# A change to a kernel

A Trainium2 kernel in raw Bass. Each change is traced through the code before it is run; then its result is given, and at the end why.

## The inputs

From the reference program:

~~~python
D_MODEL = 1024
BATCH = 1
SEQ = 256
DEPTH = 2
CTX_LEN = 256
GRID_W = 64
Q_BLOCK = 128
ROPE_THETA = 10000.0
EPS = 1e-6
MLA_HEADS = 6
MLA_Q_RANK = 256
MLA_KV_RANK = 128
MLA_NOPE = 64
MLA_ROPE = 32
MLA_V = 64
MLA_WIDTH = MLA_HEADS * MLA_V
GQA_HEADS = 6
GQA_KV_HEADS = 2
GQA_HEAD_DIM = 64
GQA_WIDTH = GQA_HEADS * GQA_HEAD_DIM
CONV_CH = 256
CONV_K = 31
MIX_WIDTH = MLA_WIDTH + GQA_WIDTH + CONV_CH
L_MLA_KV = 0
L_MLA_KR = L_MLA_KV + MLA_KV_RANK
L_GQA_K = L_MLA_KR + MLA_ROPE
L_GQA_V = L_GQA_K + GQA_KV_HEADS * GQA_HEAD_DIM
KV_COLS = L_GQA_V + GQA_KV_HEADS * GQA_HEAD_DIM
OFF_MLA_Q = 0
OFF_KV = OFF_MLA_Q + MLA_Q_RANK
OFF_GQA_Q = OFF_KV + KV_COLS
OFF_CONV = OFF_GQA_Q + GQA_WIDTH
OFF_GATE = OFF_CONV + 2 * CONV_CH
IN_COLS = OFF_GATE + MIX_WIDTH
N_MIXERS = 3
DA_HEADS = 8
DA_HEAD_DIM = 64
DA_V_DIM = 2 * DA_HEAD_DIM
ROPE_F = DA_HEAD_DIM // 4
FN_GROUPS = 8
FN_GROUP_DIM = D_MODEL // FN_GROUPS
HY_ORDER = 2
HY_EMB = 33
HY_BANDS = (HY_EMB - 1) // 2
def setup_inputs(seed=0):
    out = dict(first_inputs(seed))
    for name, value in second_inputs(seed + 1).items():
        if name != "x":
            out[name + "_2"] = value
    return out
def setup_inputs(seed=0):
    import zlib
    import numpy as np
    out = dict(_drawn_inputs(seed))
    spreads = {}
    factors = {'ctx': 3.001,
     'norm_w': 5.288,
     'b_mod': 4.539,
     'mla_q_norm': 7.526,
     'mla_kv_norm': 8.0,
     'gqa_q_norm': 8.0,
     'gqa_k_norm': 8.0,
     'conv_dw_b': 8.0,
     'conv_ln_w': 8.0,
     'conv_ln_b': 8.0,
     'conv_pw_b': 8.0,
     'norm1_g_2': 8.0,
     'norm2_g_2': 3.69,
     'attn_lq1_2': 5.543,
     'attn_lk1_2': 8.0,
     'attn_subln_g_2': 8.0,
     'fnet_b_o_2': 7.095,
     'final_g_2': 2.839}
    for name, (base, spread) in spreads.items():
        noise = np.random.default_rng([zlib.crc32(name.encode()), seed]).standard_normal(out[name].shape)
        drawn = base * np.exp(spread * noise) if base else spread * noise
        out[name] = __import__('jax').numpy.asarray(drawn.astype(out[name].dtype))
    for name, factor in factors.items():
        out[name] = (out[name] * factor).astype(out[name].dtype)
    return out
~~~

## The kernel

This version passes the check below. Parts that the changes do not touch are left out, as marked.

~~~python
from contextlib import ExitStack
import math
import numpy as np
import concourse.bass as bass
from concourse import mybir
F32 = mybir.dt.float32
F32R = mybir.dt.float32r
I32 = mybir.dt.int32
U32 = mybir.dt.uint32
ALU = mybir.AluOpType
ACT = mybir.ActivationFunctionType
AX_X = mybir.AxisListType.X
P = 128
D = 1024
KT = D // P
LAT = 256
TOK = 512
# ... lines 18 to 25 left out
ROW = LAT + 2 * PAD
# ... lines 27 to 29 left out
D_FF = 3584
FF_TILES = D_FF // P
EXPERTS = 8
SLOTS = 128
OVER = 3
FAR = 4096.0
LAM_INIT = 0.8 - 0.6 * math.exp(0.0)
SLOT = 4096
RING = 4
FRONT_RING = 3
MOE_RING = 7
HALF = SLOT // 2
HI_RING = 3
# ... lines 43 to 49 stand in the diff
FIRST = [(0, 0), (0, 1)]
FILL = [[(0, 2), (1, 0), (1, 1)], [(1, 2), (2, 0), (2, 1)], [(2, 4), (2, 5), (3, 0), (3, 1), (3, 2)]]
NORM_FILL = {2: [(2, 2)], 3: [(2, 3)], 4: [(3, 3)], 5: [(3, 4)], 6: [(3, 5)]}
def constant_table():
    t = np.zeros((P, T_ALL), np.float32)
    t[:, T_ID:T_ID + P] = np.eye(P)
    t[:, T_ONES:T_ONES + P] = 1.0
    i = np.arange(P)
    def rotation(n, half):
        r = np.zeros((n, n), np.float32)
        for m in range(n):
            if m % (2 * half) < half:
# ... lines 62 to 78 left out
    a = 2 * np.pi * np.outer(i, i) / P
    t[:, T_DFT:T_DFT + P], t[:, T_DFT + P:T_DFT + 2 * P] = np.cos(a), np.sin(a)
    tok = np.arange(LAT)
    b = 2 * np.pi * (np.outer(tok, tok) % LAT) / LAT
    norm = 1.0 / math.sqrt(LAT * P)
    for h in range(2):
        t[:, T_DFTC + h * LAT:T_DFTC + (h + 1) * LAT] = norm * np.cos(b[h * P:(h + 1) * P])
        t[:, T_DFTS + h * LAT:T_DFTS + (h + 1) * LAT] = -norm * np.sin(b[h * P:(h + 1) * P])
    t[:, T_IOTA:T_IOTA + 256] = np.arange(256)
    t[:, T_UPPER:T_UPPER + P] = (i[:, None] < i[None, :])
    for j in range(EXPERTS):
        t[:, T_SEL + j] = i % 32 == j
# ... lines 91 to 96 stand in the diff
    def __init__(self):
        self.g = 0
    def next(self):
        b, n = self.g % 8, self.g // 8
        self.g += 1
        return b, n
    def skip(self, n):
        self.g += n
def weight_chunks(a):
    def cols(w, c0, c1):
        return [(w[:, c0:c1].rearrange("(k p) n -> p k n", p=P), c1 - c0, 0)]
    def mods(parts):
# ... lines 109 to 134 left out
def build(nc, a, table, out, dumps=None):
    chunks = weight_chunks(a)
    index = {}
    for i, (name, _) in enumerate(chunks):
# ... lines 139 to 144 left out
    for i, (_, parts) in enumerate(chunks):
# ... lines 146 to 150 left out
    with ExitStack() as ctx:
        def sb(name, shape, dt=F32):
            return ctx.enter_context(nc.sbuf_tensor(name, shape, dt))
        def sem(name):
            return ctx.enter_context(nc.semaphore(name))
# ... lines 156 to 160 left out
        ring_r, H_r, modrow_r, scratch_r = [sb(name, shape, F32R) for name, shape in (
            ("ring_r", [P, RING * SLOT]), ("H_r", [P, KT * TOK]), ("modrow_r", [P, KT, P]), ("scratch_r", [P, S_SCRATCH]))]
        X_r = sb("X_r", [P, KT, TOK], F32R)
        tab = sb("tab", [P, T_ALL])
        vec = sb("vec", [P, KT, 32])
        svec = sb("svec", [P, 32])
        taps = sb("taps", [P, 2, 2 * CONV_K])
        mod = [sb(f"mod{m}", [P, (24, 24, 48, 48)[m], 2]) for m in range(4)]
        cond = sb("cond", [P, 2, KT, 34])
        root = sb("root", [P, 4, 48])
        scale_col = sb("scale_col", [P, KT, 2])
        router = sb("router", [P, KT, 32])
        lqk = sb("lqk", [64, 4])
        lprod = sb("lprod", [64, 2])
        lexp = sb("lexp", [P, 2])
        nlam = sb("nlam", [P, 1])
        subg = sb("subg", [P, 1])
        ssq = sb("ssq", [P, 4, 2 * DA_HEADS])
        nmax = sb("nmax", [P, 2, 2])
        rsum = sb("rsum", [P, 2, 2])
        rinv = sb("rinv", [P, 4, 2])
        def view(off, *shape, memory=scratch):
            n = int(np.prod(shape))
            assert off + n <= S_SCRATCH, (off, shape)
            v = memory[:, off:off + n]
            if len(shape) == 2:
                return v.rearrange("p (a b) -> p a b", a=shape[0])
            if len(shape) == 3:
                return v.rearrange("p (a b c) -> p a b c", a=shape[0], b=shape[1])
            return v
        xin = view(0, 4, D)
        rows = view(4096, D)
# ... lines 193 to 206 left out
        UP_FLAT = view(14848, 4 * ROW)
# ... lines 208 to 217 left out
        XIN2 = view(3072, 2, D)
        Q2 = view(0, DA_HEADS, TOK)
        K2 = view(4096, DA_HEADS, TOK)
        V2 = view(8192, 4, D)
# ... lines 222 to 226 left out
        HID = view(0, FF_TILES, LAT)
        SI2 = view(FF_TILES * LAT, 2, LAT)
        HID_HI = view(FF_TILES * LAT + 2 * LAT, FF_TILES, LAT, memory=scratch_r)
        HID_LO = view(0, FF_TILES, LAT, memory=scratch_r)
        FF_PARTS = (2 * FF_TILES + 2) * LAT
        HN_LO = H_r[:, :].rearrange("p (k t) -> p k t", k=KT)[:, :, 0:LAT]
        HN_HI = H_r[:, :].rearrange("p (k t) -> p k t", k=KT)[:, :, LAT:TOK]
        FG = view(12288, KT, 2, LAT)
        M0 = (MOE_RING - RING) * SLOT
        H2T = view(M0, 2, D)
        HE = view(M0 + 2048, KT, SLOTS, memory=scratch_r)
        HE_LO = modrow_r[:, :, :]
# ... lines 239 to 244 stand in the diff
        HT_LO = view(M0 + 5376, 2, 4, SLOTS, memory=scratch_r)
        Y_HI, Y_LO = X_r[:, 0:4, LAT:TOK], X_r[:, 4:8, LAT:TOK]
        HI_PARTS = [H_r[:, 0:HALF], H_r[:, HALF:2 * HALF], view(M0 + 6400, HALF, memory=scratch_r)]
        R0 = M0 + 6400 + HALF
        LG = view(R0, 2, 8)
        MX = view(R0 + 16, 2, 8)
        IXF = view(R0 + 48, 2, 8)
        OH1 = view(R0 + 64, 2, 8)
        OH2 = view(R0 + 80, 2, 8)
        MASK = view(R0 + 96, 2, 8)
        GW = view(R0 + 112, 2, 8)
        DIF = view(R0 + 128, 2)
# ... lines 257 to 265 left out
        IXU = sb("IXU", [P, 2, 8], U32)
        LIST = sb("LIST", [1, 32], I32)
        bank = [ctx.enter_context(nc.psum_tensor(f"bank{b}", [P, 512], F32)) for b in range(8)]
        ident = tab[:, T_ID:T_ID + P]
        ones = tab[:, T_ONES:T_ONES + P]
        rot = tab[:, T_ROT:T_ROT + P]
        rot32 = tab[64:96, T_ROT32:T_ROT32 + 32]
        cos, sin = tab[:, T_COS:T_COS + LAT], tab[:, T_SIN:T_SIN + LAT]
        cos32, sin32 = tab[64:96, T_COS32:T_COS32 + LAT], tab[64:96, T_SIN32:T_SIN32 + LAT]
        bank_ready = [sem(f"bank_ready{b}") for b in range(8)]
        bank_taken = [sem(f"bank_taken{b}") for b in range(8)]
        pass_ready = [sem(f"pass_ready{b}") for b in range(8)]
        pass_taken = [sem(f"pass_taken{b}") for b in range(8)]
# ... lines 279 to 292 left out
        squares_ready = sem("squares_ready")
# ... lines 294 to 307 left out
        conv_sq = sem("conv_sq")
        conv_act = sem("conv_act")
        lam_in = sem("lam_in")
        heads_seed = sem("heads_seed")
        heads_scaled = sem("heads_scaled")
        diff_ready = sem("diff_ready")
        expdiff_ready = sem("expdiff_ready")
        mask_ready = sem("mask_ready")
        sel_ready = sem("sel_ready")
        list_ready = sem("list_ready")
        pick_ready = sem("pick_ready")
        hi_ready = sem("hi_ready")
# ... lines 320 to 325 stand in the diff
        final_scaled = sem("final_scaled")
        stored = sem("stored")
        block = ctx.enter_context(nc.Block())
        def queries(l):
            return TOK if l == 0 else LAT
        def streams(n):
            return [(s, s * LAT, (s + 1) * LAT) for s in range(n // LAT)]
        def attention_steps(units, fill, rope=0):
            sent = 0
            for s in range(units + 3):
                if s < units:
                    yield "scores", s
# ... lines 338 to 351 left out
                    yield "mod first", fill[sent]
                    sent += 1
            assert sent == len(fill)
            yield "mod second", fill[-1]
        def unit1(l, u):
            per = 4 if l == 0 else 2
            stream = u % per // 2
            return (3, 4, 5, 0, 1, 2)[u // per], stream, u % 2, (TOK, LAT)[stream]
        def norm_params(i):
            return [(TOK, 0, 1, 0, R_NORM), (TOK, 1, 1, 0, R_NORM + 1), (LAT, None, None, None, R_FINAL),
                    (TOK, 2, 1, 0, R_N1), (LAT, 2, 4, 3, R_N2), (LAT, 3, 1, 0, R_N1 + 1),
                    (LAT, 3, 4, 3, R_N2 + 1), (LAT, None, None, None, R_FINAL2)][i]
        def squares(i):
            if i == 5:
                return H[:, :, LAT:TOK]
            return view(6144 if i in (1, 2) else 10752 if i < 5 else 12288, KT, TOK)
        def layer_specs(l):
            nq = queries(l)
            return [([SQ[0][:, 0:nq], SQ[1][:, 0:nq]], 1, 1, nq), ([SQ[2]], 2, 1, TOK),
                    ([SQ[3]], 3, 2, TOK)] + [([SQ[4 + j][:, 0:nq]], 3, 2, nq) for j in range(3)]
        def conv_specs(l):
            nq = queries(l)
            return [([CONV_SQ[:, c, 0:nq] for c in range(2)], 1, 1, nq)]
        TAPS = [(10, 10, 10, 10, 5, 10, 7), (3, 14, 16, 6, 4, 8, 11)]
        def spec_columns(specs):
            at, c = [], 0
            for _, _, nb, n in specs:
                at.append(c)
                c += nb * (n // P)
            return at, c
        def moe_order():
# ... lines 383 to 389 left out
        def moe_source(kind, e, i):
            w = a[f"moe_{kind}_2"][0]
            if kind == "w2":
                return w[bass.ds(e, 1), 512 * i:512 * i + 512, :].rearrange("e (k p) n -> p (e k) n", p=P)
            return w[bass.ds(e, 1), :, 512 * i:512 * i + 512].rearrange("e (k p) n -> p (e k) n", p=P)
# ... lines 395 to 399 left out
        FF_HALVES = [(f"{w}.{c}", half) for c in range(FF_CHUNKS) for half in range(2) for w in ("w1", "w3")]
        FF_HALVES += [(f"w2.{m}", half) for m in range(KT) for half in range(2)]
        def ff_half(n, memory):
            name, half = FF_HALVES[n]
            s0 = slots[index[name][0]] * SLOT
            if name.startswith("w2"):
                rows = FF_TILES // 2
                return memory[:, s0 + rows * P * half:s0 + rows * P * (half + 1)].rearrange("p (k n) -> p k n", k=rows)
            return memory[:, s0:s0 + SLOT].rearrange("p (k n) -> p k n", k=KT)[:, :, 2 * P * half:2 * P * half + 2 * P]
        def ff_high(n):
            rows, width = (FF_TILES // 2, P) if FF_HALVES[n][0].startswith("w2") else (KT, 2 * P)
            return view(FF_PARTS + n % HI_RING * HALF, rows, width, memory=scratch_r)
# ... lines 412 to 427 left out
        def high1(n):
            name, l, c0, c1 = HALVES1[n]
            rows, width = (4, 512) if c0 is None else (KT, c1 - c0)
            o = FRONT_RING * SLOT + n % 2 * HALF
            return ring_r[:, o:o + rows * width].rearrange("p (k n) -> p k n", k=rows)
# ... lines 433 to 443 left out
            return half_slot(h, ring_r, scratch_r)
        def moe_events():
            events, split = [], 0
            for c, (kind, i) in enumerate(moe_order()):
                while split < min(2 * c + HI_RING + 1, HALVES):
                    events.append(("split", split))
                    split += 1
                    if split == HI_RING:
                        events.append(("gates", 0))
                if kind == "w1":
                    events.append(("silu", i))
                    if i:
# ... lines 456 to 468 stand in the diff
            (R_NORM, a["norm_w"]), (R_N1, a["norm1_g_2"]), (R_N2, a["norm2_g_2"]), (R_FB, a["fnet_b_o_2"]),
            (R_FINAL, row(a["final_norm_w"])), (R_FINAL2, row(a["final_g_2"])),
            (R_C, a["c"]), (R_C + 1, row(a["c_ctx"])), (R_C + 2, a["c_2"]), (R_C + 3, row(a["c_ctx_2"])),
            (R_BMOD, a["b_mod"].rearrange("l (r d) -> (l r) d", d=D)),
            (R_ADA, a["ada_b_2"].rearrange("l (r d) -> (l r) d", d=D)))]
        small_loads += [(srows[r:r + src.shape[0], :], src) for r, src in (
            (S_MQ, a["mla_q_norm"].rearrange("l (r d) -> (l r) d", d=P)), (S_MKV, a["mla_kv_norm"]),
            (S_DWB, a["conv_dw_b"].rearrange("l (r d) -> (l r) d", d=P)),
            (S_LNW, a["conv_ln_w"].rearrange("l (r d) -> (l r) d", d=P)),
            (S_LNB, a["conv_ln_b"].rearrange("l (r d) -> (l r) d", d=P)),
            (S_PWB, a["conv_pw_b"].rearrange("l (r d) -> (l r) d", d=P)),
            (S_SUB, a["attn_subln_g_2"]))]
# ... lines 481 to 484 left out
        late_loads = [(router[:, :, 0:EXPERTS], a["moe_router_2"][0].rearrange("(k p) e -> p k e", p=P))]
# ... lines 486 to 490 left out
        def _(sp):
            sp.dma_start(xin[:, 0:2, :], a["x"][0].rearrange("(t p) d -> p t d", p=P)).then_inc(x_landed, 16)
            sp.dma_start(xin[:, 2:4, :], a["ctx"][0].rearrange("(t p) d -> p t d", p=P)).then_inc(x_landed, 16)
            for i, (_, parts) in enumerate(chunks):
# ... lines 495 to 499 left out
                if i == len(FIRST) * 2 + 1:
                    sp.dma_start(tab[:, T_FRONT:T_ALL], table[:, T_FRONT:T_ALL]).then_inc(table_rest_landed, 16)
# ... lines 502 to 510 left out
                    sp.wait_ge(weights_used[s], it * 3 + (used_base[s] + c // MOE_RING))
                    sp.dma_start(moe_slot(s, kind), moe_source(kind, e, i)).then_inc(weights_landed[s], 16)
            with sp.Fori(0, EXPERTS) as e:
                pass_loads(e, e)
            sp.wait_ge(list_ready, 1)
            extra = sp.value_load(LIST[0:1, 13:14], min_val=0, max_val=OVER)
            with sp.If(extra > 0):
                with sp.Fori(0, extra) as r:
                    expert = sp.value_load(LIST[0:1, bass.ds(r + EXPERTS, 1)], min_val=0, max_val=EXPERTS - 1)
                    pass_loads(expert, r + EXPERTS)
                sp.nop()
        turn_log = {}
        @block.gpsimd
# ... lines 524 to 530 stand in the diff
            taken_chunks = [0]
            release = []
            counts = {"h": 0, "h hi": 0, "sums": 0, "roots": 0, "mixed": 0, "half": 0}
            def product(out_, w, x_, first, last):
                m = nc.tensor.matmul(out_, w, x_, start=first, stop=last)
                if release and not last:
                    m.then_inc(release.pop(0), 1)
                return m
            def split_product(out_, w, x_, first, last):
                product(out_, w[0], x_[0], first, False)
                product(out_, w[0], x_[1], False, False)
                return product(out_, w[1], x_[0], False, last)
            def start():
# ... lines 544 to 561 left out
            def transposes(parts):
                b, _ = start()
                for dst, src, n in parts(bank[b]):
                    m = nc.tensor.transpose(dst, src, ident[0:n, 0:n])
# ... lines 566 to 582 left out
            def mod_pair(what, mp):
# ... lines 584 to 586 left out
                else:
# ... lines 588 to 590 left out
                    for j in range(4):
                        last = nc.tensor.matmul(bank[b][:, 4 * j:4 * j + 4], modrow[:, 0, P * j:P * j + P],
                                                tab[:, T_SEL:T_SEL + 4], start=True, stop=True)
# ... lines 594 to 596 left out
            def norm_sums(i):
# ... lines 598 to 601 left out
                for tt in range(n_tok // P):
                    last = nc.tensor.matmul(bank[b][:, tt:tt + 1], squares(i)[:, KT - 1, P * tt:P * tt + P],
                                            tab[:, T_RED:T_RED + 1], start=True, stop=True)
# ... lines 605 to 618 left out
            def spread_roots(specs):
                counts["roots"] += 1
                pe.wait_ge(root_ready, counts["roots"])
                for c0, (_, _, nb, n) in zip(spec_columns(specs)[0], specs):
                    b, _ = start()
                    for tt in range(n // P):
                        for h in range(nb):
                            c, m = c0 + nb * tt + h, P // nb
                            last = nc.tensor.matmul(bank[b][m * h:m * h + m, P * tt:P * tt + P],
                                                    root[:, 3, c:c + 1].broadcast_to([P, m]), ident,
                                                    start=True, stop=True)
                    last.then_inc(bank_ready[b], 1)
            def sums_of_squares(specs):
                b, _ = start()
                for c0, (tiles, red, nb, n) in zip(spec_columns(specs)[0], specs):
                    for tt in range(n // P):
                        for k, sq in enumerate(tiles):
                            last = product(bank[b][:, c0 + nb * tt:c0 + nb * tt + nb], sq[:, P * tt:P * tt + P],
                                           tab[:, T_RED + red:T_RED + red + nb], k == 0, k == len(tiles) - 1)
# ... lines 638 to 657 left out
            def half_columns(name, tiles, rows=range(KT), high_at=None, low_at=None):
# ... lines 659 to 663 left out
                for b, (width, x_hi, x_lo) in zip(turns, tiles):
                    out_ = bank[b][0:width, 0:x_hi(0).shape[-1]]
                    for i, k in enumerate(rows):
# ... lines 667 to 672 left out
                for b, out_, c, width, x_hi, x_lo in outs:
                    for k in rows:
                        product(out_, lo[:, k, c:c + width], x_hi(k), False, False)
                    for i, k in enumerate(rows):
# ... lines 677 to 684 left out
            def layer1(l):
# ... lines 686 to 748 left out
                for what, u in attention_steps((24, 12)[l], FILL[l], 3):
# ... lines 750 to 782 left out
                    elif what == "transposes":
# ... lines 784 to 790 left out
                    else:
                        b, _ = start()
                        pe.wait_ge(prob_ready, 24 * l + u + 1)
                        for i in range(2):
                            nc.tensor.matmul(bank[b][64 * i:64 * i + 64, P:2 * P],
                                             rinv[:, u % 4, i:i + 1].broadcast_to([P, 64]), ident,
# ... lines 797 to 814 left out
                for h in range(4):
                    half_columns(f"out{h // 2}",
                                 [(P, lambda k: H_HI[:, k, 0:nq], lambda k: GATE_LO[:, k, 0:nq])] * 2,
                                 rows=heads,
# ... lines 819 to 823 left out
            transposes(lambda bk: [(bk[:, 32 * k:32 * k + R_ALL], rows[0:R_ALL, P * k:P * k + P], R_ALL)
# ... lines 825 to 884 left out
            group([(tab[0:64, T_ONES:T_ONES + P], lprod[:, :])], lambda bk: bk[:, 0:2])
# ... lines 886 to 889 left out
            for what, u in attention_steps(2 * DA_HEADS, FILL[2]):
# ... lines 891 to 893 left out
                elif what == "scores":
# ... lines 895 to 899 left out
                elif what == "transposes":
# ... lines 901 to 904 left out
                elif what == "values":
# ... lines 906 to 958 left out
            for g in range(KT):
# ... lines 960 to 962 left out
                for tt in range(2):
                    last = product(bank[b][:, LAT * tt:LAT * tt + LAT], H[:, g, P * tt:P * tt + P],
                                   tab[:, T_DFT:T_DFT + 2 * P], True, True)
                last.then_inc(bank_ready[b], 1)
            for g in range(KT):
                pe.wait_ge(bank_taken[f_turns[g][0]], f_turns[g][1] + 1)
                group([(FG[:, g, tt, P * part:P * part + P],
                        tab[:, (T_DFTC, T_DFTS)[part] + LAT * tt:(T_DFTC, T_DFTS)[part] + LAT * tt + LAT])
# ... lines 971 to 989 left out
            for tt in range(2):
                group([(HIDDEN[:, P * tt:P * tt + P], tab[:, T_SEL:T_SEL + EXPERTS])], lambda bk: bk[:, 0:EXPERTS])
# ... lines 992 to 996 left out
            upper = tab[:, T_UPPER:T_UPPER + P]
            group([(upper, MASK[:, 0, :])], lambda bk: bk[:, 0:EXPERTS])
            group([(ones, MASK[:, 0, :]), (upper, MASK[:, 1, :])], lambda bk: bk[:, 0:EXPERTS])
            group([(MASK[:, tt, :], tab[:, T_ONES:T_ONES + 1]) for tt in range(2)], lambda bk: bk[0:EXPERTS, 0:1])
            g = t.g - 1
            pe.wait_ge(bank_taken[g % 8], g // 8 + 1)
            group([(tab[0:EXPERTS, T_UPPER:T_UPPER + EXPERTS], OVR[0:EXPERTS, :])], lambda bk: bk[0:EXPERTS, 0:1])
            pe.wait_ge(sel_ready, 1)
            b, _ = start()
            nc.tensor.matmul(bank[b][0:1, 0:OVER], tab[0:EXPERTS, T_PART:T_PART + 1], SELR[0:EXPERTS, :],
                             start=True, stop=True)
            nc.tensor.matmul(bank[b][0:1, 3:4], tab[0:EXPERTS, T_ONES:T_ONES + 1], OVR[0:EXPERTS, :],
                             start=True, stop=True).then_inc(bank_ready[b], 1)
            for g in range(t.g - 8, t.g):
                pe.wait_ge(bank_taken[g % 8], g // 8 + 1)
            for b in range(8):
                pe.sem_inc(pass_taken[b], 1)
            for _ in range(HI_RING):
                pe.sem_inc(hi_used, 1)
# ... lines 1016 to 1024 stand in the diff
                            f = P * (4 * half + k)
                            last = product(bank[5 + half][:, P * k:P * k + P], H2T[:, tt, f:f + P],
# ... lines 1027 to 1032 stand in the diff
                    h, _, kind, i, _ = next(halves)
                    assert (kind, i) == (kind_, i_)
                    k = 2 if kind == "w2" else 4
                    hi, lo = [x_.rearrange("p (k n) -> p k n", k=k) for x_ in (HI_PARTS[h % HI_RING], low_half(h))]
                    pe.wait_ge(hi_ready, j * HALVES + (SPLIT_BEFORE + h + 1))
                    for bank_ in ((3, 4) if by_bank else (None,)):
                        these = [q for q in parts if bank_ in (None, q[0])]
                        for b, x_, (row, c0), first in these:
                            product(bank[b][:, :], x_[0], hi[:, row, c0:c0 + 512], first, False)
                            product(bank[b][:, :], x_[1], hi[:, row, c0:c0 + 512], False, False)
                        pe.wait_ge(lo_ready, j * HALVES + (SPLIT_BEFORE + h + 1))
                        for n_, (b, x_, (row, c0), _) in enumerate(these):
                            ends = last and b not in [q[0] for q in these[n_ + 1:]]
                            m = product(bank[b][:, :], x_[0], lo[:, row, c0:c0 + 512], False, ends)
                            if ends:
                                m.then_inc(pass_ready[b], 1)
# ... lines 1049 to 1056 left out
                pe.wait_ge(pass_taken[7], j + 1)
                for tt in range(2):
                    nc.tensor.transpose(bank[7][:, P * tt:P * tt + P], PICK[:, 0, tt, :], ident)
                for tt in range(2):
                    last = nc.tensor.matmul(bank[7][:, LAT:LAT + 1], PICK[:, 1, tt, :], tab[:, T_ONES:T_ONES + 1],
                                            start=tt == 0, stop=tt == 1)
                last.then_inc(pass_ready[7], 1)
                pe.wait_ge(pass_taken[5], j + 2)
                pe.wait_ge(pass_taken[6], j + 2)
                for i in range(FF_CHUNKS + 1):
                    if i < FF_CHUNKS:
                        pe.wait_ge(pass_taken[0], j * 7 + (i + 1))
                        up(0, "w1", i)
                    if i:
                        pe.wait_ge(pass_taken[1], j * 8 + (i + 1))
                        pe.wait_ge(pass_taken[2], j * 8 + i)
                        for q in range(4):
                            last = nc.tensor.transpose(bank[2][:, P * q:P * q + P], HIDDEN[:, P * q:P * q + P], ident)
                        last.then_inc(pass_ready[2], 1)
                    if i < FF_CHUNKS:
# ... lines 1077 to 1083 stand in the diff
                            pe.wait_ge(pass_taken[3], j * 2 + 1)
                            pe.wait_ge(pass_taken[4], j * 2 + 1)
                        for wh in range(2):
                            half_products("w2", i - 1, [
                                (3 + half, [x_[:, (i - 1) % 2, 2 * wh + q, :] for x_ in (HT, HT_LO)],
                                 (q, 512 * half), i == 1 and wh == 0 and q == 0)
# ... lines 1090 to 1096 stand in the diff
                    if b in (1, 2):
                        pe.wait_ge(pass_taken[b], j * per + use)
                    for kk in range(2):
                        out_ = bank[b][:, LAT * kk:LAT * kk + LAT]
                        product(out_, Y_HI[:, n, P * kk:P * kk + P], PLACE, True, False)
                        last = product(out_, Y_LO[:, n, P * kk:P * kk + P], PLACE, False, True)
                    last.then_inc(pass_ready[b], 1)
                assert not release
            norm(7)
            scaled_turn = t.g - 1
            for i in range(4):
                tt, half = i // 2, i % 2
# ... lines 1109 to 1116 left out
        def _(act):
# ... lines 1118 to 1124 left out
            act.dma_start(tab[:, 0:T_FRONT], table[:, 0:T_FRONT]).then_inc(table_landed, 16)
# ... lines 1126 to 1141 left out
            def seed(columns):
                b, n = t.next()
                act.wait_ge(bank_ready[b], n + 1)
                nc.scalar.activation(root[:, 1, 0:columns], bank[b][:, 0:columns], ACT.Abs_reciprocal_sqrt,
                                     bias=tab[:, T_EPS:T_EPS + 1]).then_inc(seed_ready, 1)
# ... lines 1147 to 1205 left out
            def layer1(l):
# ... lines 1207 to 1278 left out
                for what, u in attention_steps((24, 12)[l], FILL[l], 3):
                    if what.startswith("mod"):
                        mod_step(what, u)
                    elif what == "scores":
                        score_turns[u] = [t.next(), t.next()]
                    elif what == "rope":
                        t.skip(1)
                    elif what == "exps":
# ... lines 1287 to 1292 left out
                    elif what == "transposes":
# ... lines 1294 to 1300 left out
                    elif what == "values":
# ... lines 1302 to 1359 left out
            for what, u in attention_steps(2 * DA_HEADS, FILL[2]):
                if what.startswith("mod"):
                    mod_step(what, u)
                elif what == "scores":
                    score_turns[u] = [t.next(), t.next()]
                elif what == "exps":
# ... lines 1366 to 1370 left out
                elif what == "transposes":
                    b, n = t.next()
                    take(ACT.Copy, PT2[:, u % 2, :, :], bank[b][:, :].rearrange("p (k q) -> p k q", k=4), b, n)
                elif what == "values":
# ... lines 1375 to 1381 left out
            nc.scalar.activation(ssq[:, 1, :], ssq[:, 0, :], ACT.Abs_reciprocal_sqrt, scale=1.0 / P,
                                 bias=tab[:, T_EPS:T_EPS + 1]).then_inc(heads_seed, 1)
# ... lines 1384 to 1392 left out
            for n, (name, half) in enumerate(FF_HALVES):
# ... lines 1394 to 1400 left out
                elif name.startswith("w3"):
# ... lines 1402 to 1405 left out
                elif half:
# ... lines 1407 to 1418 left out
                if g % 2 == 0:
                    take(ACT.Copy, H[:, g, 0:LAT], bank[b][:, 0:LAT], b, n)
            norm(6, x_tiles())
            b, n = t.next()
            take(ACT.Copy, HIDDEN[:, 0:LAT], bank[b][:, 0:LAT], b, n)
            t.skip(2)
            for i in range(4):
                b, n = t.next()
                take(ACT.Copy, H2T[:, i // 2, 512 * (i % 2):512 * (i % 2) + 512], bank[b][:, :], b, n)
                if i == 1:
                    act.wait_ge(diff_ready, 1)
                    nc.scalar.activation(EXD, DIF, ACT.Exp).then_inc(expdiff_ready, 1)
# ... lines 1431 to 1438 stand in the diff
                                         ACT.Copy).then_inc(tokens_hi_ready, 1)
            tokens_high(1)
            with act.Fori(0, passes) as j:
                for what, i in moe_events():
                    if what == "split":
                        if i % 2 == 0:
                            s, turn = moe_slots[i // 2 % MOE_RING], i // 2 // MOE_RING
                            act.wait_ge(weights_landed[s], j * 48 + (landed_base[s] + 16 * (turn + 1)))
                        act.wait_ge(hi_used, j * HALVES + (SPLIT_BEFORE + i + 1))
# ... lines 1448 to 1454 stand in the diff
                        nc.scalar.activation(SIL, bank[0][:, :], ACT.Silu).then_inc(pass_taken[0], 1)
                    elif what == "hidden":
                        act.wait_ge(pass_ready[2], j * 8 + (i + 1))
                        nc.scalar.activation(HT[:, i % 2, :, :],
                                             bank[2][:, :].rearrange("p (k s) -> p k s", k=4),
                                             ACT.Copy).then_inc(hidden_hi_ready, 1)
                for half in range(2):
                    act.wait_ge(pass_ready[3 + half], j * 2 + 1)
# ... lines 1463 to 1469 stand in the diff
                b, n = t.next()
                if i % 2 == 0:
                    take(ACT.Copy, OUT[:, i // 2, 0:512], bank[b][:, :], b, n)
            for g in range(t.g - 4, t.g):
                act.wait_ge(bank_taken[g % 8], g // 8 + 1)
            act.dma_start(out[0].rearrange("(t p) d -> p t d", p=P), OUT).then_inc(stored, 16)
            act.wait_ge(stored, 16)
            turn_log["act"] = t.g
        @block.vector
        def _(dve):
            t = Turns()
            v = nc.vector
# ... lines 1482 to 1494 left out
            def bcast(x_, shape, axis):
                return x_.unsqueeze(axis).broadcast_to(shape)
# ... lines 1497 to 1502 left out
            def mod_add(m, part, turn):
                b, n = turn
                dve.wait_ge(bank_ready[b], n + 1)
                r = R_BMOD + 3 * m + part if m < 2 else R_ADA + 6 * (m - 2) + part
                halves = "p (i j) s -> p i j s"
                v.tensor_tensor(mod[m][:, KT * part:KT * part + KT, :].rearrange(halves, i=2),
                                bank[b][:, 0:16].rearrange("p (j i s) -> p i j s", j=4, i=2),
                                bcast(vec[:, :, r], [P, KT, 2], 2).rearrange(halves, i=2), ALU.add)\
# ... lines 1511 to 1532 left out
            def norm(i, x_written):
# ... lines 1534 to 1553 left out
                for k in range(KT):
# ... lines 1555 to 1563 left out
                    elif m is not None:
                        last.then_inc(scaled_ready, 1)
                    elif i == 7:
# ... lines 1567 to 1584 left out
                for mp, turn in zip(fill, fill_turns):
                    mod_add(*mp, turn)
# ... lines 1587 to 1633 left out
            def layer1(l, x_written):
# ... lines 1635 to 1727 left out
                for what, u in attention_steps((24, 12)[l], FILL[l], 3):
# ... lines 1729 to 1741 left out
                    elif what == "scale":
# ... lines 1743 to 1745 left out
                    elif what == "transposes":
# ... lines 1747 to 1751 left out
                    elif what == "values":
# ... lines 1753 to 1769 left out
            v.memset(router[:, :, EXPERTS:32], 0.0)
# ... lines 1771 to 1831 left out
            for what, u in attention_steps(2 * DA_HEADS, FILL[2]):
                if what.startswith("mod"):
                    mod_step(what, u)
                elif what == "scores":
                    score_turns[u] = [t.next(), t.next()]
                    row_max(u, score_turns[u], TOK)
                elif what == "scale":
# ... lines 1839 to 1846 left out
                elif what in ("transposes", "values"):
# ... lines 1848 to 1879 left out
            for s in range(RING, MOE_RING):
                dve.sem_inc(weights_used[s], 1)
# ... lines 1882 to 1901 left out
            iota = tab[:, T_IOTA:T_IOTA + 256]
            t.skip(1)
            for tt in range(2):
                b, n = ready()
                v.tensor_copy(LG[:, tt, :], bank[b][:, 0:EXPERTS]).then_inc(bank_taken[b], 1)
# ... lines 1907 to 1914 left out
            for tt in range(2):
                v.tensor_scalar(OH1[:, tt, :], iota[:, 0:EXPERTS], IXF[:, tt, 0:1], None, ALU.is_equal)
                last = v.tensor_scalar(OH2[:, tt, :], iota[:, 0:EXPERTS], IXF[:, tt, 1:2], None, ALU.is_equal)
# ... lines 1918 to 1932 left out
            for tt in range(2):
                b, n = ready()
                v.tensor_tensor(POSM[:, tt, :], bank[b][:, 0:EXPERTS], NMSK[:, tt, :], ALU.add)\
                    .then_inc(bank_taken[b], 1)
            b, n = ready()
            v.tensor_scalar(OVR[0:EXPERTS, :], bank[b][0:EXPERTS, 0:1], float(SLOTS), None, ALU.is_gt)\
                .then_inc(bank_taken[b], 1)
            b, n = ready()
            v.tensor_copy(RNK[0:EXPERTS, :], bank[b][0:EXPERTS, 0:1]).then_inc(bank_taken[b], 1)
            written(b, n)
            v.tensor_scalar(SELR[0:EXPERTS, :], iota[0:EXPERTS, 0:OVER], RNK[0:EXPERTS, :], OVR[0:EXPERTS, :],
                            ALU.is_equal, ALU.mult).then_inc(sel_ready, 1)
            link(v.memset(LISTF[0:1, :], 0.0))
            v.tensor_copy(LISTF[0:1, 0:EXPERTS], iota[0:1, 0:EXPERTS])
            v.memset(LISTF[0:1, 16 + EXPERTS:16 + EXPERTS + OVER], float(SLOTS))
            b, n = ready()
            v.tensor_copy(LISTF[0:1, EXPERTS:EXPERTS + OVER], bank[b][0:1, 0:OVER])
            v.tensor_scalar(LISTF[0:1, 12:13], bank[b][0:1, 3:4], float(EXPERTS), None, ALU.add)
            v.tensor_copy(LISTF[0:1, 13:14], bank[b][0:1, 3:4]).then_inc(bank_taken[b], 1)
            written(b, n)
            v.tensor_copy(LIST[:, :], LISTF[0:1, :]).then_inc(list_ready, 1)
            dve.wait_ge(list_ready, 1)
            passes = dve.value_load(LIST[0:1, 12:13], min_val=EXPERTS, max_val=EXPERTS + OVER)
            def pick(e, off):
                for tt in range(2):
                    col = POSM[:, tt, bass.ds(e, 1)]
                    v.tensor_scalar(PICK[:, 0, tt, :], tab[:, bass.ds(off + T_IOTA, P)], col, None, ALU.is_equal)
# ... lines 1960 to 1967 stand in the diff
                                    HE[:, ks, :].bitcast(F32), ALU.subtract).then_inc(pass_taken[5 + half], 1)
            pick(0, 0)
            tokens_low(1)
            with dve.Fori(0, passes) as j:
                for what, i in moe_events():
                    if what == "split":
                        dve.wait_ge(hi_ready, j * HALVES + (SPLIT_BEFORE + i + 1))
# ... lines 1975 to 1988 stand in the diff
                        v.tensor_tensor(HIDDEN, SIL, bank[1][:, :], ALU.mult).then_inc(pass_taken[1], 1)
                    elif what == "hidden":
                        dve.wait_ge(hidden_hi_ready, j * 7 + (FF_TILES + i + 1))
                        v.tensor_tensor(HT_LO[:, i % 2, :, :],
                                        bank[2][:, :].rearrange("p (k s) -> p k s", k=4),
                                        HT[:, i % 2, :, :].bitcast(F32), ALU.subtract).then_inc(pass_taken[2], 1)
                for half in range(2):
                    dve.wait_ge(y_hi_ready, j * 2 + (half + 1))
                    v.scalar_tensor_tensor(Y_LO[:, 2 * half:2 * half + 2, :],
# ... lines 1998 to 2004 stand in the diff
                    for kk in range(2):
                        k = 2 * n_ + kk
                        last = v.scalar_tensor_tensor(X[:, k, 0:LAT], bank[b][:, LAT * kk:LAT * kk + LAT],
                                                      mod[3][:, 5 * KT + k, 0:1], X[:, k, 0:LAT], ALU.mult, ALU.add)
# ... lines 2009 to 2014 stand in the diff
                    b, n = ready()
                    v.tensor_copy(OUT[:, i // 2, 512:1024], bank[b][:, :]).then_inc(bank_taken[b], 1)
                else:
                    t.skip(1)
            turn_log["dve"] = t.g
        assert len(set(turn_log.values())) == 1, turn_log
_INS = ['x', 'c', 'ctx', 'c_ctx', 'norm_w', 'w_mod', 'b_mod', 'w_in', 'mla_q_norm', 'mla_w_uq', 'mla_kv_norm',
        'mla_w_ukv', 'gqa_q_norm', 'gqa_k_norm', 'conv_dw_w', 'conv_dw_b', 'conv_ln_w', 'conv_ln_b', 'conv_pw_w',
        'conv_pw_b', 'w_out', 'final_norm_w', 'c_2', 'ctx_2', 'c_ctx_2', 'ada_w_2', 'ada_b_2', 'norm1_g_2',
        'norm2_g_2', 'attn_w_qkv_2', 'attn_lq1_2', 'attn_lk1_2', 'attn_lq2_2', 'attn_lk2_2', 'attn_subln_g_2',
        'attn_w_o_2', 'fnet_w_o_2', 'fnet_b_o_2', 'ff_w1_2', 'ff_w3_2', 'ff_w2_2', 'moe_router_2', 'moe_w1_2',
        'moe_w3_2', 'moe_w2_2', 'final_g_2']
def kernel(**inputs):
# ... lines 2028 to 2031 left out
    for name in _INS:
        arr = np.ascontiguousarray(inputs[name])
        arrays[f"in_{name}"] = arr
        aps[name] = nc.dram_tensor(f"in_{name}", arr.shape, mybir.dt.from_np(arr.dtype), kind="ExternalInput").ap()
    arrays["in_table"] = constant_table()
    table = nc.dram_tensor("in_table", (P, T_ALL), F32, kind="ExternalInput").ap()
    out = nc.dram_tensor("out_0", (1, LAT, D), F32, kind="ExternalOutput").ap()
# ... lines 2039 to 2041 left out
~~~

## The check

Each version is built for the chip and then run in the instruction-level simulator with its race detector on. The run must end, and the outputs must be finite and agree with the reference within bounds. A version can fail by a data race, a semaphore race, a deadlock, NaN or inf, wrong values, a read of memory that it has not written, or a refusal by the build. The simulator fills memory that was never written with NaN and refuses most reads of bytes that still belong to an earlier tile. The race detector takes semaphore waits and drains, with what follows from them, as order. Queue order serves between TensorE's matmuls and transposes, except in the row-tile case below; on another engine it does not order a compute instruction's write after an earlier compute instruction's read, whatever the distance. It also counts as data races, when nothing orders them, two engines on one PSUM bank and 32-partition quadrant, reads included; two matmuls from different row tiles of one tiling mode into one bank and quadrant; and two Pool instructions in which different Q7 cores both read or both write the same 16 partitions, the cores being counted from each operand's start partition. A wait on an engine's compute instruction covers its earlier compute instructions. Most reads of SBUF or PSUM bytes last written under another tensor's name are refused, padding included.

## Change 1, to the kernel above

~~~diff
--- before.py
+++ after.py
@@ -43,7 +43,7 @@
 FF_CHUNKS = D_FF // 512
 R_NORM, R_N1, R_N2, R_FB, R_FINAL, R_FINAL2, R_C, R_BMOD, R_ADA, R_ALL = 0, 2, 4, 6, 7, 8, 9, 13, 19, 31
 S_MQ, S_MKV, S_GQ, S_GK, S_DWB, S_LNW, S_LNB, S_PWB, S_SUB, S_ALL = 0, 4, 6, 8, 10, 14, 18, 22, 26, 27
-T_ID, T_SEL, T_PART, T_RED, T_EPS, T_FRONT = 0, 128, 136, 137, 142, 160
+T_ID, T_SEL, T_PART, T_RED, T_EPS, T_ROW, T_FRONT = 0, 128, 136, 137, 142, 143, 160
 T_ONES, T_ROT, T_ROT32 = 160, 288, 416
 T_COS, T_SIN, T_COS32, T_SIN32 = 448, 704, 960, 1216
 T_DFT, T_DFTC, T_DFTS, T_IOTA, T_UPPER, T_ALL = 1472, 1728, 2240, 2752, 3008, 3136
@@ -91,6 +91,7 @@
     t[:, T_PART] = i
     t[:, T_RED], t[:, T_RED + 1], t[:, T_RED + 2] = 1 / D, 1 / Q_RANK, 1 / P
     t[:, T_EPS] = EPS
+    t[:, T_ROW], t[:, T_ROW + 1] = i + 1, i + 1 + P
     t[:64, T_RED + 3] = t[64:, T_RED + 4] = 1 / GQA_D
     return t
 class Turns:
@@ -239,6 +240,9 @@
         PICK = view(M0 + 3072, 2, 2, P)
         PLACE = view(M0 + 3584, LAT, memory=scratch_r)
         slot_gate = sb("slot_gate", [P, 1])
+        slot_row = sb("slot_row", [P, 1], I32)
+        GATHERED = H2T[:, 0, :]
+        token_rows = nc.dram_tensor("token_rows", (1 + LAT, D), F32).ap()
         SIL = cond[:, :, :, :].rearrange("p a b c -> p (a b c)")[:, 0:512]
         HIDDEN = view(M0 + 3840, 512)
         HT = view(M0 + 4352, 2, 4, SLOTS, memory=scratch_r)
@@ -320,6 +324,11 @@
         lo_ready = sem("lo_ready")
         hi_used = sem("hi_used")
         y_hi_ready = sem("y_hi_ready")
+        zeros_set = sem("zeros_set")
+        zero_row_stored = sem("zero_row_stored")
+        rows_stored = sem("rows_stored")
+        tokens_landed = sem("tokens_landed")
+        slot_rows_ready = sem("slot_rows_ready")
         tokens_hi_ready = sem("tokens_hi_ready")
         hidden_hi_ready = sem("hidden_hi_ready")
         moe_added = sem("moe_added")
@@ -456,13 +465,15 @@
                         events.append(("hidden", i - 1))
                 if kind == "w3":
                     events.append(("multiply", i))
+                    if i == 0:
+                        events.append(("rows", 0))
                 if (kind, i) == ("w2", FF_CHUNKS - 2):
                     events.append(("hidden", FF_CHUNKS - 1))
                     events.append(("tokens", 0))
             return events
         used_base = loads + [1] * (MOE_RING - RING)
         landed_base = total + [0] * (MOE_RING - RING)
-        OUT = view(M0, 2, D)
+        OUT = view(0, 2, D)
         def row(v):
             return v.rearrange("(a d) -> a d", a=1)
         small_loads = [(rows[r:r + src.shape[0], :], src) for r, src in (
@@ -524,7 +535,21 @@
         def _(pool):
             for dst, src in small_loads[1::2]:
                 pool.dma_start(dst, src).then_inc(vectors2_landed, 16)
+            nc.gpsimd.memset(UP_FLAT, 0.0).then_inc(zeros_set, 1)
+            pool.wait_ge(zeros_set, 1)
+            pool.dma_start(token_rows[0:1, :], UP_FLAT[0:1, 0:D]).then_inc(zero_row_stored, 16)
+            pool.wait_ge(zero_row_stored, 16)
             nc.gpsimd.memset(UP_FLAT, 0.0).then_inc(pads_clear, 1)
+            pool.wait_ge(pass_taken[7], 1)
+            for tt in range(2):
+                pool.dma_start(token_rows[1 + P * tt:1 + P * tt + P, :], H2T[:, tt, :]).then_inc(rows_stored, 16)
+            pool.wait_ge(rows_stored, 32)
+            for n in range(EXPERTS + OVER):
+                pool.wait_ge(slot_rows_ready, n + 1)
+                pool.indirect_dma_start(GATHERED, None, token_rows[:, :],
+                                        bass.IndirectOffsetOnAxis(ap=slot_row[:, 0:1], axis=0))\
+                    .then_inc(tokens_landed, 16)
+            pool.wait_ge(tokens_landed, 16 * (EXPERTS + OVER))
         @block.tensor
         def _(pe):
             t = Turns()
@@ -1016,9 +1041,9 @@
             assert not release
             pe.wait_ge(list_ready, 1)
             passes = pe.value_load(LIST[0:1, 12:13], min_val=EXPERTS, max_val=EXPERTS + OVER)
-            def gather(turn, halves=(0, 1)):
+            def gather(turn):
                 pe.wait_ge(pick_ready, turn)
-                for half in halves:
+                for half in range(2):
                     pe.wait_ge(pass_taken[5 + half], turn)
                     for k in range(4):
                         for tt in range(2):
@@ -1027,6 +1052,14 @@
                                            PICK[:, 0, tt, :], tt == 0, tt == 1)
                     last.then_inc(pass_ready[5 + half], 1)
             gather(1)
+            def turn_gathered(j):
+                pe.wait_ge(tokens_landed, j * 16 + 16)
+                for half in range(2):
+                    pe.wait_ge(pass_taken[5 + half], j + 2)
+                    for k in range(4):
+                        f = P * (4 * half + k)
+                        last = nc.tensor.transpose(bank[5 + half][:, P * k:P * k + P], GATHERED[:, f:f + P], ident)
+                    last.then_inc(pass_ready[5 + half], 1)
             with pe.Fori(0, passes) as j:
                 halves = iter(half_chunks())
                 def half_products(kind_, i_, parts, last, by_bank=False):
@@ -1077,7 +1110,14 @@
                         pe.wait_ge(pass_taken[1], j * 8 + (i + 1))
                         up(1, "w3", i)
                     else:
-                        gather(j + 2, (0,))
+                        turn_gathered(j)
+                    if i == 0:
+                        pe.wait_ge(pick_ready, j + 2)
+                        pe.wait_ge(pass_taken[7], j + 2)
+                        for tt in range(2):
+                            last = nc.tensor.matmul(bank[7][:, 0:1], PICK[:, 0, tt, :], tab[:, T_ROW + tt:T_ROW + tt + 1],
+                                                    start=tt == 0, stop=tt == 1)
+                        last.then_inc(pass_ready[7], 1)
                     if i:
                         pe.wait_ge(pass_taken[2], j * 8 + (i + 1))
                         if i == 1:
@@ -1090,7 +1130,6 @@
                                 for q in range(2) for half in range(2)], i == FF_CHUNKS and wh == 1,
                                 i == FF_CHUNKS and wh == 1)
                         release.append(weights_used[moe_slots[at["w2", i - 1] % MOE_RING]])
-                gather(j + 2, (1,))
                 for n, (b, per, use) in enumerate(COMBINED):
                     if n % 2 == 0:
                         pe.wait_ge(pass_taken[3 + n // 2], j * 2 + 2)
@@ -1431,8 +1470,8 @@
             t.skip(2 + 1 + 1 + 1)
             act.wait_ge(list_ready, 1)
             passes = act.value_load(LIST[0:1, 12:13], min_val=EXPERTS, max_val=EXPERTS + OVER)
-            def tokens_high(turn, halves=(0, 1)):
-                for half in halves:
+            def tokens_high(turn):
+                for half in range(2):
                     act.wait_ge(pass_ready[5 + half], turn)
                     nc.scalar.activation(HE[:, 4 * half:4 * half + 4, :],
                                          bank[5 + half][:, :].rearrange("p (k s) -> p k s", k=4),
@@ -1448,7 +1487,7 @@
                         nc.scalar.activation(HI_PARTS[i % HI_RING], raw_half(i), ACT.Copy)\
                             .then_inc(hi_ready, 1)
                     elif what == "tokens":
-                        tokens_high(j + 2, (0,))
+                        tokens_high(j + 2)
                     elif what == "silu":
                         act.wait_ge(pass_ready[0], j * 7 + (i + 1))
                         act.wait_ge(pass_taken[1], j * 8 + (i + 1))
@@ -1463,7 +1502,6 @@
                     nc.scalar.activation(Y_HI[:, 2 * half:2 * half + 2, :],
                                          bank[3 + half][:, :].rearrange("p (a b) -> p a b", a=2), ACT.Identity,
                                          scale=slot_gate[:, 0:1]).then_inc(y_hi_ready, 1)
-                tokens_high(j + 2, (1,))
             act.wait_ge(moe_added, 1)
             norm(7, None)
             for i in range(4):
@@ -1960,8 +1998,8 @@
                     last = v.tensor_scalar(PICK[:, 1, tt, :], tab[:, bass.ds(off + T_IOTA, P)], col,
                                            GW[:, tt, bass.ds(e, 1)], ALU.is_equal, ALU.mult)
                 last.then_inc(pick_ready, 1)
-            def tokens_low(turn, halves=(0, 1)):
-                for half in halves:
+            def tokens_low(turn):
+                for half in range(2):
                     dve.wait_ge(tokens_hi_ready, turn * 2 + (half - 1))
                     ks = slice(4 * half, 4 * half + 4)
                     v.tensor_tensor(HE_LO[:, ks, :], bank[5 + half][:, :].rearrange("p (k s) -> p k s", k=4),
@@ -1975,14 +2013,17 @@
                         v.tensor_tensor(low_half(i), raw_half(i), HI_PARTS[i % HI_RING].bitcast(F32),
                                         ALU.subtract).then_inc(lo_ready, 1)
                     elif what == "tokens":
-                        tokens_low(j + 2, (0,))
+                        tokens_low(j + 2)
                     elif what == "gates":
-                        dve.wait_ge(pass_ready[7], j + 1)
+                        dve.wait_ge(pass_ready[7], j * 2 + 1)
                         v.tensor_copy(slot_gate[:, :], bank[7][:, LAT:LAT + 1])
                         v.tensor_copy(PLACE, bank[7][:, 0:LAT]).then_inc(pass_taken[7], 1)
                         e = dve.value_load(LIST[0:1, bass.ds(j + 1, 1)], min_val=0, max_val=EXPERTS - 1)
                         off = dve.value_load(LIST[0:1, bass.ds(j + 17, 1)], min_val=0, max_val=SLOTS)
                         pick(e, off)
+                    elif what == "rows":
+                        dve.wait_ge(pass_ready[7], j * 2 + 2)
+                        v.tensor_copy(slot_row[:, :], bank[7][:, 0:1]).then_inc(slot_rows_ready, 1)
                     elif what == "multiply":
                         dve.wait_ge(pass_ready[1], j * 8 + (i + 1))
                         dve.wait_ge(pass_taken[0], j * 7 + (i + 2))
@@ -1998,7 +2039,6 @@
                                            bank[3 + half][:, :].rearrange("p (a b) -> p a b", a=2), slot_gate[:, 0:1],
                                            Y_HI[:, 2 * half:2 * half + 2, :].bitcast(F32), ALU.mult, ALU.subtract)\
                         .then_inc(pass_taken[3 + half], 1)
-                tokens_low(j + 2, (1,))
                 dve.wait_ge(pass_taken[4], j * 2 + 1)
                 for n_, (b, per, use) in enumerate(COMBINED):
                     dve.wait_ge(pass_ready[b], j * per + use)
@@ -2009,6 +2049,8 @@
                     last.then_inc(pass_taken[b], 1)
             link(v.memset(nmax[:, :, :], 0.0))
             v.memset(nmax[:, :, :], 0.0).then_inc(moe_added, 1)
+            for _ in range(OVER):
+                dve.sem_inc(slot_rows_ready, 1)
             norm(7, None)
             for i in range(4):
                 if i % 2:
~~~

### Trace

1. Hunks in order.
- T_ROW = 143 and table columns 143, 144 hold i+1 and i+129.
- New slot_row (int32 [128,1]), GATHERED = H2T[:,0,:], and DRAM token_rows (257 x 1024).
- Five new semaphores.
- moe_events gains ("rows", 0) after multiply 0. OUT moves from view(M0) to view(0).
- Pool stores a zero row, stores H2T to token_rows, then runs 11 indirect gathers into GATHERED.
- PE: gather(1) stays; turn_gathered(j) transposes GATHERED into banks 5 and 6; a new matmul writes bank 7 column 0. The late gather(j+2,(1,)) goes.
- ACT and DVE: tokens_high and tokens_low do both halves at "tokens"; their tails go.
- DVE: gates waits pass_ready[7] at 2j+1; rows waits 2j+2 and writes slot_row. After the loop, OVER = 3 plain increments of slot_rows_ready.

2. Table. T_EPS is column 142 and T_FRONT is 160, so columns 143 and 144 are free and lie in the part that ACT loads early. A one-hot column times i+1 or i+129 gives 1..256, and an empty slot gives 0. Row 0 is the zero row and token t sits at row t+1, so the largest index, 256, is in bounds for 257 rows.

3. Zero row. Pool memsets UP_FLAT, waits zeros_set, DMAs UP_FLAT[0:1,0:1024], waits 16, then memsets again with pads_clear. Is that last memset a write after an unordered read? `pool.wait_ge(zero_row_stored, 16)` closes it. Row 0 is on the Pool queue before the later stores, and its full count is waited for. The length of UP_FLAT is 4*ROW with ROW >= 256, so 1024 elements fit.

4. Does the H2T store wait for H2T? Pool waits pass_taken[7] >= 1. The first increment is PE's `pe.sem_inc(pass_taken[b], 1)`, after waits on bank_taken for the last 8 turns. ACT skips 5 turns after the four H2T copies, so copies 1, 2 and 3 are inside those 8. Copy 0 is earlier on ACT and covered by copy 1's wait. DVE's increments of that semaphore come only after PE's bank 7 work. Closed. rows_stored 32 is the full sum of the two DMAs.

5. First gather against PE's gather(1), which reads H2T. For j=0 Pool needs slot_rows_ready 1. DVE's copy gives that after pass_ready[7] >= 2. PE's second bank 7 increment follows gather(1) on PE. PE completes matmuls in order, so the reads are over. Closed.

6. Bank 7 counts. j=0: transposes and gate matmul give pass_ready[7]=1; DVE gates takes them, and pass_taken[7] = 2. PE waits j+2 = 2 and pick_ready 2, then matmul column 0 and pass_ready[7]=2; rows copies it, slot_rows_ready=1. j=3: 7, then 8, and pass_taken[7] = 5 = j+2. j=7: 15, then 16.
The rows copy does not increment pass_taken[7]; can PE's next-pass transposes hit bank 7 while DVE reads it? turn_gathered(j) waits tokens_landed 16j+16. That DMA waits slot_rows_ready j+1, which the copy signals. PE reaches pass j+1 only after it. Closed.

7. PICK and slot_row reuse. gates of pass j+1 waits pass_ready[7] >= 2j+3, after PE's column-0 matmul of pass j, so PICK is free. slot_row is rewritten after pass_ready[7] >= 2j+4, later on PE than its wait for tokens_landed, so the earlier DMA has read its indices. GATHERED is rewritten only after that same PE point, past the transposes. One gather is in flight at a time inside the loop, so 16j+16 is a sound count.

8. Banks 5 and 6. The transpose of GATHERED[:, f:f+128] gives feature by slot, which is what gather produced. pass_taken[5], [6] start at 1 and each gains one per tokens_low, so j+2 is met once turn j+1's low part was taken. In this pass turn_gathered follows all the up products on PE, so ACT overwriting HE after pass_ready is ordered. The "tokens" event precedes the Y evacuation on both ACT and DVE, and PE issues turn_gathered before its last w2 products. No wait cycle appears.

9. Operands. The DMA is issued from Pool, which the Trainium skill's DMA page requires for an indirect DMA. Its index is int32, both payload sides are fp32, and nothing touches PSUM from Pool or DMA. The int32 copy from a PSUM fp32 column goes to SBUF on DVE.

10. After the loop. The number of passes is 8 to 11, while Pool always runs `for n in range(EXPERTS + OVER)`, 11 gathers. With 8 passes DVE brought slot_rows_ready to 8, and the three `dve.sem_inc(slot_rows_ready, 1)` release gathers n = 8, 9, 10. With 9 or 10 passes two or one are left over. These have valid indices, as slot_row keeps its last value. They end, so there is no hang at Pool's last wait.
Where do they write? H2T = view(M0, 2, D), with M0 = (7-4)*4096 = 12288. GATHERED is therefore scratch elements 12288 to 13311 on all 128 partitions.

11. Who else uses those bytes then? OUT was there and has moved to 0..2047. The old slot in that place has been read by PE's products before moe_added, so the new home closes. But norm(7) follows at once: squares(7) returns `view(6144 if i in (1, 2) else 10752 if i < 5 else 12288, KT, TOK)`, elements 12288 to 16383. Its k=0 slice with 256 tokens is 12288..12543 and its k=1 slice 12800..13055, both inside GATHERED.
ACT enters norm(7) on `act.wait_ge(moe_added, 1)`. DVE enters it right after the sem_incs. Neither waits for tokens_landed beyond what PE saw for the real passes. PE's norm(7) comes after waits of at most 16*passes. Pool alone waits 16*11, as its last line.
So is anything between a surplus gather's write and the squares? moe_added is signalled before the release, and gather completion goes only to Pool. Nothing printed orders them.

12. Limits of step 11. The lines of norm that write the squares are left out. The printed reader takes squares(i)[:, KT-1, :], which suggests a running sum through all eight k slices. Slice 7 alone (15872 on) would miss GATHERED, but its sum must come from the squares of all k, for which the view has KT slices. Whether a surplus exists depends on the routing. 512 assignments over 8 experts average 64, and an expert needs more than 128 to add a pass. Only with exactly three such experts is there no surplus, which is unlikely.

13. Weighing. The in-loop handshakes close by steps 5 to 8. The surplus gathers after the loop are released with no order against norm(7)'s squares in the same bytes. The forecast is a data race in SBUF between an indirect DMA write of GATHERED and the accesses of squares(7). Wrong values could follow from the same overlap, but the race comes first. The remaining chance of passing is three overflowing experts, or hidden lines that keep slices 0 and 1 untouched.

Verdict before the run: it fails with a data race (chance of passing: 14 in 100).

### Result

The version failed with a data race.

~~~text
RaceCondition: Single-core race (core 0)
WRITE(scratch) without proper synchronization with prior op WRITE(scratch) that updates tokens_landed to 144, but this WRITE only waited on tokens_landed >= 128. The prior op is SDMA packets on SWDGE queue 0 (qPoolDynamic) engines 0,1,2,3,4,5,6,7,8,9,10,11,12,13,14,15 (#23 on engine 0).
Prior Instruction I-568 :  PL DMACopy out=[dt.float32@scratch_set+12288:[[21400, 128], [1, 1024]]] in=[dt.float32@token_rows_set:[[1024, 257], [1, 1024]], dt.int32@slot_row_set:[[1, 128], [1, 1]], R[Pool_last_index_566]] queue=qPoolDynamic mode=Copy oob_is_err=True cce_op=AluOpType.bypass single_packet=False ant_dge_precooked=False  update:S[tokens_landed]+=16
Current Instruction I-10205 : ACT Activation wait:S[moe_added]>=1 out=[dt.float32@scratch_set+12288:[[21400, 128], [1, 256]]] in=[dt.float32@X_set:[[4096, 128], [1, 256]], 0, 1, 0] func=ActivationFunctionType.Square  update:S[squares_ready]++1
~~~

## Trying a fix

Step 11 found it: 144 is the ninth gather, first surplus; ACT's Square at 12288 had 128 through moe_added. moe_added must follow all 176, covering every engine behind it. Likewise, surplus gathers overwrite GATHERED with no wait between them; Pool must await each.

~~~diff
--- before.py
+++ after.py
@@ -550,5 +550,5 @@
                                         bass.IndirectOffsetOnAxis(ap=slot_row[:, 0:1], axis=0))\
                     .then_inc(tokens_landed, 16)
-            pool.wait_ge(tokens_landed, 16 * (EXPERTS + OVER))
+                pool.wait_ge(tokens_landed, 16 * (n + 1))
         @block.tensor
         def _(pe):
@@ -2049,7 +2049,8 @@
                     last.then_inc(pass_taken[b], 1)
             link(v.memset(nmax[:, :, :], 0.0))
-            v.memset(nmax[:, :, :], 0.0).then_inc(moe_added, 1)
             for _ in range(OVER):
                 dve.sem_inc(slot_rows_ready, 1)
+            dve.wait_ge(tokens_landed, 16 * (EXPERTS + OVER))
+            v.memset(nmax[:, :, :], 0.0).then_inc(moe_added, 1)
             norm(7, None)
             for i in range(4):
~~~

Eight to eleven passes plus three increments give slot_rows_ready at least 11, so all eleven gathers run and 176 is reached before moe_added. ACT's Square and DVE's norm(7) then follow every write, and the gathers follow one another. No cycle appears: the increments precede DVE's wait, and Pool waits only for its own DMA. What remains is a fault hidden behind the first one, such as OUT's new place against left-out lines; passing is likely. Chance of passing: 86 in 100.

The patched version passed the check.

The pass confirms that holding `moe_added` back for 176 ends the reported race; neither of the two waits was tested alone, and the patched version was not run on a chip. The patch cures the fault and gives up overlap of surplus gathers with `norm(7)`. "moe_added must follow" is too strong: waits on ACT and DVE would serve. "Pool waits only for its own DMA" is false: it also waits `slot_rows_ready, n + 1`.

## Why change 1 failed

The deciding rule, from the Trainium skill's DMA page: DMA data is ordered for an engine that waits for the full completion count, or for work ordered after such a wait. Before the change no DMA wrote `H2T`, and `moe_added` followed the loop's work. A chip can be harmed too, since a late gather may replace squares before they are summed. Change 1 was not run on a chip.

The trace in hindsight. Steps 10 and 11 decided it. The message settles two doubts of step 12: there was a surplus, and the Square does write slice 0, which rested on left-out lines. Step 11 goes too far in "moe_added is signalled before the release": the increment sits on a memset, while `dve.sem_inc` is a separate later instruction, so the printed code gives issue order only. The race stands either way. Step 7 limited its claim to "inside the loop", and no step asked whether gathers 8, 9 and 10 race with each other; the patched version orders them.

To carry over. For every DMA, a surplus one released by bare increments included, check that whatever next uses its destination, another DMA included, is ordered after its completion, for example by a wait for its full completion count.
